# A change to a kernel

A Trainium2 kernel in raw Bass. Each change is traced through the code before it is run; then its result is given, and at the end why.

## The inputs

From the reference program:

~~~python
D_MODEL = 1024
BATCH = 1
SEQ = 512
DEPTH = 2
GRID_W = 64
CTX_LEN = 256
N_EVEN = (DEPTH + 1) // 2
N_ODD = DEPTH // 2
HEAD_DIM = 64
ATTN_HEADS = (D_MODEL // 2) // HEAD_DIM
ATTN_KV_HEADS = ATTN_HEADS // 4
ATTN_GROUP = ATTN_HEADS // ATTN_KV_HEADS
WINDOW = 128
ATTN_BLOCK = 128
ROPE_BASE = 10000.0
HGRN_EXPAND = 128
HGRN_WIDTH = D_MODEL // 2
HGRN_HEADS = HGRN_WIDTH // HGRN_EXPAND
HGRN_DK = HGRN_EXPAND
HGRN_DV = HGRN_EXPAND
CHUNK = 64
RET_HEADS = 4
RET_DK = D_MODEL // RET_HEADS
RET_DV = 2 * RET_DK
RET_BASE = 10000.0
FFN_HIDDEN = -(-8 * D_MODEL // (3 * 256)) * 256
A_Q = ATTN_HEADS * HEAD_DIM
A_KV = ATTN_KV_HEADS * HEAD_DIM
EVEN_PARTS = (('a_q', A_Q), ('a_k', A_KV), ('a_v', A_KV), ('b_q', HGRN_WIDTH), ('b_ff', HGRN_WIDTH),
              ('b_fb', HGRN_WIDTH), ('b_i', HGRN_WIDTH), ('b_g', HGRN_WIDTH))
EVEN_IN = A_Q + 2 * A_KV + 5 * HGRN_WIDTH
EVEN_OUT = A_Q + HGRN_HEADS * HGRN_DV
ODD_OUT = RET_HEADS * RET_DV
EPS = 1e-6
DEPTH_2 = 1
def setup_inputs(seed=0):
    out = dict(first_inputs(seed))
    for name, value in second_inputs(seed + 1).items():
        if name != "x":
            out[name + "_2"] = value
    return out
def setup_inputs(seed=0):
    import zlib
    import numpy as np
    out = dict(_drawn_inputs(seed))
    spreads = {}
    factors = {'norm_g': 4.55,
     'attn_qk_norm_g': 8.0,
     'attn_sink': 8.0,
     'hgrn_out_norm_g': 8.0,
     'hgrn_lb': 8.0,
     'norm_w_2': 7.304,
     'ada_b_2': 8.0,
     'a_log_2': 2.966,
     'dn_norm_w_2': 8.0,
     'final_norm_w_2': 2.786}
    for name, (base, spread) in spreads.items():
        noise = np.random.default_rng([zlib.crc32(name.encode()), seed]).standard_normal(out[name].shape)
        drawn = base * np.exp(spread * noise) if base else spread * noise
        out[name] = jnp.asarray(drawn.astype(out[name].dtype))
    for name, factor in factors.items():
        out[name] = (out[name] * factor).astype(out[name].dtype)
    return out
~~~

## The kernel

This version passes the check below. Parts that the changes do not touch are left out, as marked.

~~~python
from collections import namedtuple
from contextlib import ExitStack
import numpy as np
import concourse.bass as bass
from concourse import mybir
F32 = mybir.dt.float32
F32R = mybir.dt.float32r
U32 = mybir.dt.uint32
ALU = mybir.AluOpType
ACT = mybir.ActivationFunctionType
AX_X = mybir.AxisListType.X
P = 128
D = 1024
DC = D // P
# ... lines 15 to 19 left out
SLOT = 2048
# ... lines 21 to 24 left out
def constants():
# ... lines 26 to 53 left out
    out["restart"] = np.broadcast_to((np.arange(TOK) % 64 != 0).astype(f), (P, TOK)).copy()
# ... lines 55 to 109 left out
Tile = namedtuple("Tile", "job t kc words index units first_unit start")
Job = namedtuple("Job", "name x_hi x_lo units act dve ready", defaults=(None, None, None))
class Ring:
    def __init__(self, plan):
# ... lines 114 to 116 left out
        self.begun = False
# ... lines 118 to 120 left out
class Map:
    def __init__(self, first, end):
        self.free = [(first, end)]
    def take(self, size):
        for n, (a, b) in enumerate(self.free):
# ... lines 126 to 139 left out
        self.part = part
# ... lines 141 to 147 left out
def wait(eng, sem, count):
    if not isinstance(count, int) or count > 0:
        eng.wait_ge(sem, count)
def over_tiles(eng, n, body, peel=0, unrolled=False):
# ... lines 152 to 161 left out
    if pairs > first:
        with eng.Fori(first, pairs) as i:
# ... lines 164 to 167 left out
def program(nc, io):
# ... lines 169 to 175 left out
    with ExitStack() as top:
        def sem(name):
            return top.enter_context(nc.semaphore(name))
# ... lines 179 to 192 left out
        stage = sb(top, "stage", [P, 2, SLOT])
# ... lines 194 to 204 left out
        hi_ready = sem("weights_hi_ready")
        lo_ready = sem("weights_lo_ready")
# ... lines 207 to 209 left out
        def issue(sp, parity_of, t_expr, src, index, words):
            wait(sp, lo_ready, t_expr - 1)
            sp.dma_start(stage[:, parity_of, 0:words], src[bass.ds(index, 1)].rearrange("o p n -> p (o n)"))\
                .then_inc(w_landed[parity_of], 16)
        def issue_next(sp, upto_tile):
            while ring.issued < min(upto_tile, len(plan)):
                src, index, words = plan[ring.issued]
                issue(sp, ring.issued % 2, ring.issued, src, index, words)
                ring.issued += 1
        def issue_stage(sp, n):
            if ring.issued == ring.tile + 2 and n > 4:
                src, first, words = plan[ring.issued]
                base = ring.issued
                pairs = (n - 2) // 2
                with sp.Fori(0, pairs) as i:
                    for j in range(2):
                        issue(sp, (base + j) % 2, 2 * i + (base + j), src, 2 * i + (first + j), words)
                ring.issued += 2 * pairs
            issue_next(sp, ring.tile + n + 2)
        def landed(eng, t, parity):
# ... lines 230 to 232 left out
            if half is not None:
                eng.wait_ge(w_landed[slot], 16 * (first + half))
            else:
                eng.wait_ge(w_landed[slot], 8 * (t - parity) + 16 * first)
# ... lines 237 to 251 left out
        def linear(name, x_hi, x_lo, units, evac_act=None, evac_dve=None, source=None, ahead=False,
# ... lines 253 to 255 left out
            words = kc * nt
            units_of = units if callable(units) else lambda t: units
            U = len(units_of(0))
            c0 = ring.unit
            with ExitStack() as scope:
                if ring.buffers is None:
                    w_hi = sb(scope, f"{name}_w_hi", [P, 2, words], F32R)
                    w_lo = sb(scope, f"{name}_w_lo", [P, 2, words], F32R)
                else:
                    w_hi, w_lo = ring.buffers
                begun = ring.begun
                ring.begun = ahead
                next_words = ring.plan[ring.tile + n][2] if ahead else 0
                def slot_of(t_parity):
                    return (ring.tile + t_parity) % 2
                acc = psum(scope, f"{name}_acc", [P, 2, 2, 512])
                made = source(scope) if source else None
                def results(j):
                    return [acc[:, (c0 + j * U + u) % 2] for u in range(U)]
                def counts(t):
                    return lambda u: t * U + (c0 + u + 1)
                with stage_block() as block:
# ... lines 278 to 288 left out
                    def _(act):
                        def round_hi(t, j, size=words):
                            slot = landed(act, t, j)
                            if not isinstance(t, int) or t >= 2:
                                act.wait_ge(unit_done, (t - 1) * U + c0)
                            nc.scalar.copy(w_hi[:, slot, 0:size], stage[:, slot, 0:size]).then_inc(hi_ready, 1)
                        if not begun:
                            round_hi(0, 0)
                        if made:
                            made["act"](act)
                        def body(t, j, last):
                            if not last:
                                round_hi(t + 1, 1 - j)
                            elif ahead:
                                round_hi(n, n % 2, next_words)
# ... lines 304 to 309 left out
                    def _(pool):
                        def take_lo(t, j, size=words):
                            pool.wait_ge(hi_ready, t + (ring.split + 1))
                            if not isinstance(t, int) or t >= 2:
                                wait(pool, unit_done, (t - 1) * U + c0)
                            slot = slot_of(j)
                            nc.gpsimd.tensor_tensor(w_lo[:, slot, 0:size], stage[:, slot, 0:size],
                                                    w_hi[:, slot, 0:size].bitcast(F32), ALU.subtract)\
                                .then_inc(lo_ready, 1)
                        def body(t, j, last):
                            if not (begun and isinstance(t, int) and t == 0):
                                take_lo(t, j)
                        over_tiles(pool, n, body, peel=1 if begun else 0, unrolled=side is not None)
                        if ahead:
                            take_lo(n, n % 2, next_words)
                    @block.tensor
                    def _(pe):
                        if made and made["pe"]:
                            made["pe"](pe)
                        def body(t, j, last):
                            hi = w_hi[:, slot_of(j), 0:words].rearrange("p (k n) -> p k n", k=kc)
                            lo = w_lo[:, slot_of(j), 0:words].rearrange("p (k n) -> p k n", k=kc)
                            for u, unit in enumerate(units_of(t)):
                                out = acc[:, (c0 + j * U + u) % 2]
                                if not isinstance(t, int) or c0 + t * U + u >= 2:
                                    wait(pe, unit_free, t * U + (c0 + u - 1))
                                if u == 0:
                                    pe.wait_ge(hi_ready, t + (ring.split + 1))
                                for part in ("hi", "lo"):
                                    if part == "lo" and u == 0:
                                        pe.wait_ge(lo_ready, t + (ring.tile + 1))
                                    w = hi if part == "hi" else lo
                                    for k in range(kc):
                                        if made and made["ready"] and part == "hi" and u == 0 and isinstance(t, int) and t == 0:
                                            pe.wait_ge(made["ready"], made["first"] + k + 1)
                                        for xi, x in enumerate((x_hi, x_lo) if part == "hi" else (x_hi,)):
                                            begin = part == "hi" and k == 0 and xi == 0
                                            end = part == "lo" and k == kc - 1
                                            if unit[0] == "F":
                                                for b, (s, m) in enumerate(unit[2]):
                                                    mm = nc.tensor.matmul(out[0:min(P, nt), b, 0:m],
                                                                          w[:, k, unit[1]:unit[1] + min(P, nt)],
                                                                          x[:, k, s:s + m], start=begin, stop=end)
                                            else:
                                                mm = nc.tensor.matmul(out[:, 0, 0:unit[3]], x[:, k, unit[1]],
                                                                      w[:, k, unit[2]:unit[2] + unit[3]],
                                                                      start=begin, stop=end)
                                mm.then_inc(unit_done, 1)
                        over_tiles(pe, n, body, peel=1 if made else 0, unrolled=side is not None)
                    @block.vector
                    def _(dve):
                        if made:
                            made["dve"](dve)
                        def body(t, j, last):
                            if side is not None:
                                side["dve"](dve, t)
                            if evac_dve:
                                evac_dve(dve, t, j, counts(t), results(j))
                        if evac_dve or side is not None:
                            over_tiles(dve, n, body, unrolled=side is not None)
            ring.tile += n
            ring.split += n
            ring.unit += n * U
        def chain(jobs, acc, ahead=False):
            w_hi, w_lo = ring.buffers
            begun = ring.begun
            ring.begun = ahead
            tiles, starts, place = [], {}, 0
            for job in jobs:
                n, kc, nt = shapes[job.name]
                assert plan[ring.tile][0] is io["w_" + SHARED.get(job.name, (job.name, 0))[0]]
                starts[job.name] = []
                for t in range(n):
                    starts[job.name].append(place)
                    units = job.units(t) if callable(job.units) else job.units
                    tiles.append(Tile(job, t, kc, kc * nt, ring.tile, units, ring.unit, place))
                    place += 3 * kc * len(units)
                    ring.tile += 1
                    ring.unit += len(units)
                ring.split += n
            end = ring.tile
            following = plan[end][2] if ahead else 0
            def unit_end(w, u):
# ... lines 393 to 437 stand in the diff
                    hi = w_hi[:, w.index % 2, 0:w.words].rearrange("p (k n) -> p k n", k=kc)
                    lo = w_lo[:, w.index % 2, 0:w.words].rearrange("p (k n) -> p k n", k=kc)
                    x_hi, x_lo = w.job.x_hi, w.job.x_lo
                    place = w.start
                    for u, unit in enumerate(w.units):
                        out = acc[:, (w.first_unit + u) % 2, :]
                        yield place
                        pe.wait_ge(unit_free, w.first_unit + u - 1)
                        if u == 0:
                            pe.wait_ge(hi_ready, w.index + 1)
                        for part in ("hi", "lo"):
                            if part == "lo" and u == 0:
                                pe.wait_ge(lo_ready, w.index + 1)
                            weights = hi if part == "hi" else lo
                            for k in range(kc):
                                if w.job.ready and part == "hi" and u == 0 and w.t == 0:
                                    pe.wait_ge(w.job.ready[0], w.job.ready[1] + k + 1)
                                for xi, x in enumerate((x_hi, x_lo) if part == "hi" else (x_hi,)):
                                    begin = part == "hi" and k == 0 and xi == 0
                                    last = part == "lo" and k == kc - 1
                                    if unit[0] == "F":
                                        mm = nc.tensor.matmul(out[0:min(P, nt), 0:LAT],
                                                              weights[:, k, unit[1]:unit[1] + min(P, nt)],
                                                              x[:, k, :], start=begin, stop=last)
                                    else:
                                        mm = nc.tensor.matmul(out[:, 0:unit[3]], x[:, k, unit[1]],
                                                              weights[:, k, unit[2]:unit[2] + unit[3]],
                                                              start=begin, stop=last)
                                    if last:
                                        mm.then_inc(unit_done, 1)
                                    place += 1
                                    yield place
            return dict(sp=of_sp, act=of_act, dve=of_dve, pool=of_pool, pe=of_pe, starts=starts, end=place)
        def share_weight_buffers(scope):
            def drop():
                ring.buffers = None
            shared_scopes[0] += 1
            ring.buffers = [sb(scope, f"shared{shared_scopes[0]}_w_{part}", [P, 2, SLOT], F32R) for part in ("hi", "lo")]
            scope.callback(drop)
        shared_scopes = [0]
        ALL = [(0, LAT), (LAT, CTX)]
# ... lines 479 to 483 left out
        def norm_split(x_of, groups, hi, lo, inputs=(), scales=None, home=None):
# ... lines 485 to 489 left out
            def source(scope):
# ... lines 491 to 497 left out
                def of_act(act):
# ... lines 499 to 507 left out
                    for b, (s, m, _, _) in enumerate(groups):
# ... lines 509 to 517 left out
                def of_pe(pe):
                    for landed_sem, count in inputs:
                        pe.wait_ge(landed_sem, count)
                    for c in range(DC):
                        pe.wait_ge(S["squares"], done["squares"] + c + 1)
                        for b, (s, m, _, _) in enumerate(groups):
# ... lines 524 to 526 left out
                def of_dve(dve):
# ... lines 528 to 535 left out
                    def low(c):
                        dve.wait_ge(S["hi"], done["hi"] + c + 1)
                        for s, m, _, b in groups:
                            last = nc.vector.scalar_tensor_tensor(
                                lo[:, c, s:s + m], scaled[:, c % 2, s:s + m], b(c),
                                hi[:, c, s:s + m].bitcast(F32), ALU.add, ALU.subtract)
# ... lines 542 to 565 left out
        def cut(src, hi, lo, chunks):
            base = cut_done[0]
            cut_done[0] += chunks
            def source(scope):
                def of_act(act):
                    with act.Fori(0, chunks) as c:
                        nc.scalar.copy(hi[:, bass.ds(c, 1), :], src[:, bass.ds(c, 1), :]).then_inc(cut_sem["hi"], 1)
                def of_dve(dve):
                    with dve.Fori(0, chunks) as c:
                        dve.wait_ge(cut_sem["hi"], c + (base + 1))
                        nc.vector.tensor_tensor(lo[:, bass.ds(c, 1), :], src[:, bass.ds(c, 1), :],
                                                hi[:, bass.ds(c, 1), :].bitcast(F32), ALU.subtract)\
# ... lines 578 to 582 left out
        def feed_forward(layer, x_hi, x_lo, segs, residual, source, in_side=None, out_side=()):
# ... lines 584 to 586 left out
            for half in (0, 1):
                base = ffn_done[0]
                ffn_done[0] += HALF
                with ExitStack() as scope:
                    h_hi = sb(scope, f"ffn{layer}{half}_hi", [P, HALF, T], F32R)
                    h_lo = sb(scope, f"ffn{layer}{half}_lo", [P, HALF, T], F32R)
                    with ExitStack() as inner:
                        gate = sb(inner, f"ffn{layer}{half}_gate", [P, T])
                        hidden = sb(inner, f"ffn{layer}{half}_hidden", [P, T])
                        def evac_act(act, t, j, count, res):
                            act.wait_ge(unit_done, count(0))
                            for b, (s, m) in enumerate(segs):
# ... lines 599 to 601 left out
                            nc.scalar.copy(h_hi[:, bass.ds(t, 1), :], hidden[:].rearrange("p (o n) -> p o n", o=1))\
                                .then_inc(ffn_sem["hi"], 1)
                        def evac_dve(dve, t, j, count, res):
# ... lines 605 to 607 left out
                            for b, (s, m) in enumerate(segs):
# ... lines 609 to 612 left out
                            nc.vector.tensor_tensor(h_lo[:, bass.ds(t, 1), :],
                                                    hidden[:].rearrange("p (o n) -> p o n", o=1),
                                                    h_hi[:, bass.ds(t, 1), :].bitcast(F32), ALU.subtract)\
                                .then_inc(ffn_sem["lo"], 1)
                        linear(f"f{layer}i{half}", x_hi, x_lo, feature_units(segs), evac_act, evac_dve,
                               source if half == 0 else None, ahead=True, side=in_side(inner) if in_side and half == 0 else None)
                    with ExitStack() as inner:
                        side = out_side[half](inner) if out_side else None
                        linear(f"f{layer}o{half}", h_hi, h_lo, [("F", 0, segs)], None, residual, ahead=half == 0,
                               side=side)
            weights.close()
        def add_residual(segs, gates, per_tile):
            def evac(dve, t, j, count, res):
                for u in range(per_tile):
                    dve.wait_ge(unit_done, count(u))
                    for b, (s, m) in enumerate(segs):
                        c = t * per_tile + u
                        x = x_lat[:, bass.ds(c, 1), :] if s == 0 else x_ctx[0][:, bass.ds(c, 1), :]
                        x = x.rearrange("p o n -> p (o n)")
                        last = nc.vector.scalar_tensor_tensor(
                            x, res[u][:, b, 0:m], gates[b][:, bass.ds(c, 1)], x, ALU.mult, ALU.add)
                    last.then_inc(unit_free, 1)
            return evac
# ... lines 636 to 657 left out
        def modulation(tiles, conds, buffer, product):
            slots = buffer.shape[1]
            base, slot_base, conds_base = mod_begun["sums"], list(mod_begun["slots"]), mod_begun["conds"]
            mod_begun["sums"] += sum(len(whos) for _, _, whos in tiles)
            mod_begun["conds"] += 1
            for n in range(len(tiles)):
                mod_begun["slots"][n % slots] += 1
            def sums_before(n):
                return base + sum(len(whos) for _, _, whos in tiles[:n])
# ... lines 667 to 671 left out
            def load(sp, n):
                if n >= slots:
                    sp.wait_ge(mod_summed, sums_before(n - slots + 1))
                layer, m, _ = tiles[n]
                sp.dma_start(buffer[:, n % slots, :], io["w_mod"][48 * layer + m])\
                    .then_inc(slot_landed[n % slots], 16)
            def sum_up(dve, n):
                layer, m, whos = tiles[n]
# ... lines 680 to 682 left out
                for i, v in enumerate(whos):
# ... lines 684 to 711 left out
        BOTH = (0, 1)
# ... lines 713 to 735 left out
        def gates_and_next(scope):
            tiles = [t for c in range(DC) for t in ((0, 40 + c, BOTH), (1, c, BOTH), (1, DC + c, BOTH))]
            made = modulation(tiles, sb(scope, "conds_c", [P, 2, D])[:], sb(scope, "mod_slots_c", [P, 2, D]),
                              psum(scope, "mod_product_c", [P, D])[:])
            return made["spread"](0, len(tiles), DC, scale_mixer_1)
# ... lines 741 to 754 left out
        def copy_units(buf, first, per_tile=2, func=ACT.Identity):
            def evac(act, t, j, count, res):
                for u in range(per_tile):
                    act.wait_ge(unit_done, count(u))
                    width = buf.shape[2]
                    for b, s in enumerate(range(0, width, 512)):
                        m = min(512, width - s)
                        last = nc.scalar.activation(
                            buf[:, bass.ds(t * per_tile + (first + u), 1), s:s + m],
                            res[u][:, b:b + 1, 0:m], func)
                    last.then_inc(unit_free, 1)
            return evac
# ... lines 767 to 793 left out
        def attend(tag, blocks, heads, q_copies, out_copies, width, kb_max, cols_out, scale, lse=None):
# ... lines 795 to 797 left out
            with ExitStack() as scope:
# ... lines 799 to 811 left out
                def slot_of(h):
                    n = heads[h]["column"] // 64
                    return slice(n, n + 1)
                def before(i, h, lag):
                    return i * H + (H + max(h + 1 - lag, 0))
                def key_blocks(i, h):
                    return sum(k[1] for k in heads[h]["keys"](i)) // P
                with stage_block() as block:
                    @block.tensor
                    def _(pe):
                        def scores(i, h):
# ... lines 823 to 825 left out
                            for b, (_, m, rhs, _) in enumerate(heads[h]["keys"](i)):
# ... lines 827 to 836 left out
                        def mix_values(i, h):
# ... lines 838 to 842 left out
                            for b, v in enumerate(heads[h]["values"](i)):
# ... lines 844 to 870 left out
                    def _(dve):
                        def read_scores(i, h):
# ... lines 873 to 880 left out
                            for b, (s, m, _, mask) in enumerate(head["keys"](i)):
# ... lines 882 to 893 left out
                        with dve.Fori(0, blocks) as i:
# ... lines 895 to 905 left out
                            if lse is not None:
                                dve.wait_ge(S["log"], i + 2)
                                nc.vector.tensor_tensor(lse[:, bass.ds(i, 1), :].rearrange("p o h -> p (o h)"),
                                                        log_total[:], minus_max[:], ALU.subtract)\
                                    .then_inc(S["lse"], 1)
                    @block.scalar
                    def _(act):
# ... lines 913 to 918 left out
                        def copy_turned(i, h):
# ... lines 920 to 922 left out
                            nc.scalar.copy(probs[:, h % 2, 0:n], p_turned[:, 0:n]).then_inc(S["turned_read"], 1)
                        def copy_out(i):
                            act.wait_ge(S["out"], i + 1)
                            for dst, src in out_copies(i - 1, p_out):
                                last = nc.scalar.copy(dst, src)
                            last.then_inc(S["out_read"], 1)
                        def block_of_queries(i, first):
                            act.wait_ge(S["scores"], i * H + H)
                            for dst, src in q_copies(i):
                                last = nc.scalar.copy(dst, src)
# ... lines 933 to 970 left out
        def evac_akv(act, t, j, count, res):
            act.wait_ge(unit_done, count(0))
            nc.scalar.copy(qk[:, 4, 0:LAT], res[0][:, 0, :])
            nc.scalar.copy(qk[:, 4, LAT:TOK], res[0][:, 1, 0:CTX]).then_inc(unit_free, 1)
            for b in range(6):
                act.wait_ge(unit_done, count(1 + b))
                nc.scalar.copy(v_pad[:, b + 1 if b < 4 else b + 2, :], res[1 + b][:, 0, 0:P]).then_inc(unit_free, 1)
        linear("akv", n_hi, n_lo, [("F", 0, ALL)] + [("T", slice(b * P, (b + 1) * P), P, P) for b in range(6)],
               evac_akv, loads=[(axial[:], "axial", hn["tables"]), (rotT[:], "rotT", hn["tables"]),
                                (ones64[:], "ones64", hn["tables"]), (window[:], "window", window_ready)])
        with ExitStack() as scope:
# ... lines 982 to 988 left out
            with stage_block() as block:
# ... lines 990 to 1006 left out
                def _(act):
                    def copy_context(c):
                        act.wait_ge(hn["normed"], c + 1)
                        ctx = qk[:, c, LAT:TOK] if c < 4 else k_pad[:, 2 * P + LAT:2 * P + TOK]
                        nc.scalar.copy(ctx, unit[:, c % 2, LAT:TOK]).then_inc(hn["context"], 1)
# ... lines 1012 to 1069 left out
        with ExitStack() as scope:
# ... lines 1071 to 1079 left out
            def head_of(h, with_lat):
                g = h // 4
                half = slice(64 * g, 64 * g + 64)
# ... lines 1083 to 1109 left out
        def head_norm(tag, heads, per, width, out, gain=None, gate=None, within=False, each=None):
            S = counted_from(head_norm_sem, {})
            segs = [(s, min(512, width - s)) for s in range(0, width, 512)]
            def source(scope):
# ... lines 1114 to 1116 left out
                def of_act(act):
                    def root(h):
# ... lines 1119 to 1121 left out
                        for b, (s, m) in enumerate(segs):
# ... lines 1123 to 1135 left out
                def of_pe(pe):
                    for h in range(heads):
                        if h >= 2:
                            pe.wait_ge(S["root"], h - 1)
                        for j in range(per):
                            n = h * per + j
                            pe.wait_ge(S["squares"], n + 1)
                            for b, (s, m) in enumerate(segs):
# ... lines 1144 to 1193 left out
        linear("bq", n_hi, n_lo, feature_units(ALL), copy_units(q_silu, 0, func=ACT.Silu), ahead=True,
               side=mixer_mod["spread"](0, 6, 2))
        linear("bg", n_hi, n_lo, feature_units(ALL), copy_units(g_silu, 0, func=ACT.Silu), ahead=True,
               side=mixer_mod["spread"](6, 6, 2))
        linear("bf", n_hi, n_lo, feature_units(ALL), copy_units(keep, 0, func=ACT.Sigmoid), ahead=True,
               side=mixer_mod["spread"](12, 12, 4, scale_ffn))
        def token_units(blocks, nt=256):
            return [("T", slice(b * P, (b + 1) * P), 0, nt) for b in range(blocks)]
        def copy_token_units(buf, blocks, first=0):
            def evac(act, t, j, count, res):
                for b in range(blocks):
                    act.wait_ge(unit_done, count(b))
                    nc.scalar.copy(buf[:, first + b, bass.ds(t * 256, 256)], res[b][:, 0, 0:256]).then_inc(unit_free, 1)
            return evac
# ... lines 1208 to 1218 left out
        with ExitStack() as scope:
# ... lines 1220 to 1240 left out
            with stage_block() as block:
# ... lines 1242 to 1246 left out
                def _(dve):
# ... lines 1248 to 1250 left out
                    nc.vector.tensor_tensor(bound[:, 1, :], a, bound[:, 0, :], ALU.subtract)
                    nc.vector.tensor_tensor(bound[:, 2, :], b, bound[:, 0, :], ALU.subtract).then_inc(gs["top"], 1)
# ... lines 1253 to 1261 left out
                    def exponents(n):
# ... lines 1263 to 1266 left out
                        way = slice(None, None, 1 if d == 0 else -1)
# ... lines 1268 to 1273 left out
                        nc.vector.tensor_tensor(by_chunk(q_ref[:, x, :]), by_chunk(cum), at_chunk(cum, REF[d]),
                                                ALU.subtract)
                        nc.vector.tensor_tensor(by_chunk(k_end[:, x, :]), at_chunk(cum, LAST[d]), by_chunk(cum),
                                                ALU.subtract).then_inc(gs["dist"], 1)
# ... lines 1278 to 1283 left out
                    def mask_scores(n):
# ... lines 1285 to 1287 left out
                        for odd in range(2):
                            part = slice(64 * odd, 64 * odd + 64)
# ... lines 1290 to 1294 left out
                    def chain_states(n):
                        d = n % 2
                        dve.wait_ge(gs["kv"], n + 1)
                        for link, (a, b) in enumerate(zip(ORDER[d], ORDER[d][1:])):
# ... lines 1299 to 1320 left out
                def _(act):
# ... lines 1322 to 1338 left out
                    def copy_turned(n):
                        act.wait_ge(gs["turned"], n + 1)
                        wait(act, gs["kv"], n)
                        for odd in range(2):
                            part = slice(64 * odd, 64 * odd + 64)
                            last = nc.scalar.copy(k_end_tok[part, odd:CH:2, :],
                                                  p_turned[part, 0:TOK].rearrange("p (c n) -> p c n", n=P))
                        last.then_inc(gs["turned_read"], 1)
                    def copy_out(h):
                        act.wait_ge(gs["out"], h + 1)
                        nc.scalar.copy(mixed_0[:, 4 + h, :], p_out[:, 0:TOK]).then_inc(gs["out_read"], 1)
# ... lines 1350 to 1372 left out
                def _(pe):
# ... lines 1374 to 1380 left out
                    def score(n):
# ... lines 1382 to 1384 left out
                        for c in range(CH):
                            for half in range(2):
                                key = c * 64 + 32 * half
                                first, width = (0, 64) if half == d else (32 * half, 32)
                                part, col = slice(key % P, key % P + 32), (c // 2) * 64 + first
# ... lines 1390 to 1401 left out
                    def sum_out(h, half):
# ... lines 1403 to 1406 left out
                        for b in range(3 * half, 3 * half + 3):
# ... lines 1408 to 1411 left out
                            for c in (2 * b, 2 * b + 1):
                                tok = slice(c * 64, c * 64 + 64)
# ... lines 1414 to 1450 left out
        with ExitStack() as scope:
# ... lines 1452 to 1455 left out
            linear("ckv0", c_hi, c_lo, feature_units([(0, CTX)]), copy_units(k_ctx1, 0), source=norm_c, ahead=True)
# ... lines 1457 to 1467 left out
        with ExitStack() as scope:
# ... lines 1469 to 1475 left out
            def evac_rope(dve, t, j, count, res):
# ... lines 1477 to 1483 left out
                nc.vector.tensor_tensor(qk_ret[:, bass.ds(2 * t, 1), :].rearrange("p o n -> p (o n)"),
                                        part[:, 0, :], part[:, 3, :], ALU.subtract)
                nc.vector.tensor_tensor(qk_ret[:, bass.ds(2 * t + 1, 1), :].rearrange("p o n -> p (o n)"),
                                        part[:, 2, :], part[:, 1, :], ALU.add).then_inc(rope_turned, 1)
            linear("rqk", n1_hi, n1_lo, feature_units(ONLY_LAT), None, evac_rope, norm_d, ahead=True)
# ... lines 1489 to 1494 left out
        with ExitStack() as scope:
# ... lines 1496 to 1499 left out
            with stage_block() as block:
# ... lines 1501 to 1543 left out
                def _(act):
                    for h in range(RET_H):
                        act.wait_ge(rs["mixed"], (h + 1) * KB)
                        for e in range(4):
                            last = nc.scalar.copy(ret_out(h, e), p_mixed[:, e, :])
# ... lines 1549 to 1553 left out
        def gate_linear(name, x_hi, x_lo, buf, func, other=None, ahead=False, source=None):
# ... lines 1555 to 1557 left out
            with ExitStack() as scope:
# ... lines 1559 to 1576 left out
                linear(name, x_hi, x_lo, feature_units(ONLY_LAT), evac_act, evac_dve, source, ahead)
        weights = ExitStack()
        share_weight_buffers(weights)
        gate_linear("rg", n1_hi, n1_lo, qk_ret, ACT.Silu, ahead=True, source=ret_norm)
# ... lines 1581 to 1608 left out
        ba = sb(dn, "dn_beta_a", [P, NB, 16])
        upper = sb(dn, "upper", [P, P])
        levels = sb(dn, "levels", [P, 7, P])
        beta = sb(dn, "dn_beta", [P, NB, DN_H])
        g_tok = sb(dn, "dn_g", [P, NB, DN_H])
        g_cum = sb(dn, "dn_g_cum", [P, NB, DN_H])
        a_in = sb(dn, "dn_a_in", [P, NB, DN_H])
        a_abs = sb(dn, "dn_a_abs", [P, NB, DN_H])
        rate = sb(dn, "dn_rate", [P, DN_H])
        row_of = sb(dn, "delta_row_of", [P, 6, 8])
        roots = sb(dn, "delta_roots", [8, LAT])
        def two_of(name, shape):
            return [sb(dn, f"delta_{name}_{a}", shape) for a in range(2)]
        last_col, end_col, bg_col = (two_of(n, [P, NB]) for n in ("last_col", "end_col", "bg_col"))
        k_end_t = two_of("k_end", [P, LAT])
        (q_unit, k_unit, grow, low, high, k_beta, v_beta, join, inv, inv_t, half_t) = (
            two_of(n, [P, LAT]) for n in ("q_unit", "k_unit", "grow", "low", "high", "k_beta",
                                         "v_beta", "join", "inv", "inv_t", "half_t"))
        fresh = low
        state2 = two_of("state", [P, P])
        acc2 = psum(dn, "two_acc", [P, 2, 512])
        banks = [[psum(dn, f"delta_p{a}{b}", [P, LAT]) for b in range(3)] for a in range(2)]
        dc = {k: sem("dn_" + k) for k in ("rows", "turned", "columns", "tables", "softplus", "g", "cum",
                                          "ready", "gate", "gate_read")}
        d = {k: sem("delta_" + k) for k in (
            "squares", "sums", "roots", "rstd", "unit", "spread", "last", "distances", "exps", "grown", "bg",
            "norms", "turned", "tokens", "grams", "kq", "masked", "lower", "eye", "join", "half", "half_read", "step",
            "next", "solved", "solved_read", "seen", "written", "fresh", "stored", "out", "out_read", "y_norms",
            "y_scaled", "y_done")}
        norm_f = norm_split(
            x_only, [(0, LAT, lambda c: scale_2[:, c:c + 1], lambda c: ada[:, c:c + 1])], t_hi, t_lo,
            home=(nc.alloc_sbuf_tensor_at("norm_f_squares", [P, 2, LAT], F32, offset=places["delta_high_0"]),
                  nc.alloc_sbuf_tensor_at("norm_f_rstd", [P, LAT], F32, offset=places["delta_join_0"]),
                  banks[0][0][:].rearrange("p (o n) -> p o n", o=1)))(dn)
        def conv_unit(pair):
            def evac(dve, t, u, done, out):
                n = 6 * pair + 2 * t + u
                first = SMALL["conv"][0] + 4 * (2 * (pair + 4 * t) + u)
                def tap(k):
                    return small[:, first + k:first + k + 1]
                dve.wait_ge(unit_done, done)
# ... lines 1650 to 1655 stand in the diff
                dve.wait_ge(conv_sem, 4 * n + 4)
                dve.wait_ge(unit_free, done - 1)
                dve.sem_inc(unit_free, 1)
            return evac
# ... lines 1660 to 1665 stand in the diff
                    act.wait_ge(d["unit"], 2 * (pair - 1))
                nc.scalar.activation(qkv[pair % 2][:, 2 * t + u, :], conv[:, n % 2, :], ACT.Silu).then_inc(silu_sem, 1)
            return evac
        def z_unit(pair):
            def evac(act, t, u, done, out):
                act.wait_ge(unit_done, done)
                wait(act, dc["gate_read"], 2 * (pair - 1) + u + 1)
                nc.scalar.activation(z_gate[:, u, :], out, ACT.Silu).then_inc(dc["gate"], 1)
                act.wait_ge(dc["gate"], 2 * pair + u + 1)
                act.wait_ge(unit_free, done - 1)
                act.sem_inc(unit_free, 1)
            return evac
        def t_gate_unit(act, t, u, done, out):
            act.wait_ge(unit_done, done)
            if t == 0 and u == 0:
                act.wait_ge(d["turned"], 6)
                act.wait_ge(d["unit"], 6)
            nc.scalar.activation(t_gate[:, 2 * t + u, :], out, ACT.Silu).then_inc(unit_free, 1)
        def ba_unit(act, t, u, done, out):
            act.wait_ge(unit_done, done)
            nc.scalar.copy(ba_rows[:], out[0:2 * DN_H, :]).then_inc(dc["rows"], 1)
            act.wait_ge(dc["rows"], 1)
            act.sem_inc(unit_free, 1)
        LAT_UNITS = feature_units(ONLY_LAT)
        jobs = [Job("dba", t_hi, t_lo, [("F", 0, ONLY_LAT)], act=ba_unit, ready=(norm_f["ready"], norm_f["first"])),
                Job("dqkv0", t_hi, t_lo, LAT_UNITS, act=silu_unit(0), dve=conv_unit(0))]
        for pair in range(3):
            jobs += [Job(f"dqkv{pair + 1}", t_hi, t_lo, LAT_UNITS, act=silu_unit(pair + 1), dve=conv_unit(pair + 1)),
                     Job(f"dz{pair}", t_hi, t_lo, LAT_UNITS, act=z_unit(pair))]
        jobs += [Job("dz3", t_hi, t_lo, LAT_UNITS, act=z_unit(3)), Job("tz", t_hi, t_lo, LAT_UNITS, act=t_gate_unit)]
        line = chain(jobs, acc2, ahead=True)
        STEPS = [("spread", 10), ("sums", 6), ("norms", 24), ("turned", 12), ("grams", 12), ("kq", 8), ("y_norms", 4),
                 ("half0", 10)]
        for m in range(1, 7):
            STEPS += [(f"half{m}", 5), (f"full{m}", 5)]
        STEPS += [("solved", 6), ("written0", 8)]
        for c in range(1, NB):
            STEPS += [(f"seen{c}", 6), (f"written{c}", 5)]
        weight, total_weight = {}, 0
        for step, w in STEPS:
            total_weight += w
            weight[step] = total_weight
        LAST = 40
        span = (line["end"] - LAST - 24 - 144) / 4
        def place(pair, step):
            if pair < 4:
                return 24 + 144 + span * (pair + weight[step] / total_weight)
            return line["end"] - LAST + {"sums": 12, "y_norms": 36}[step]
# ... lines 1714 to 1727 left out
        with stage_block() as block:
# ... lines 1729 to 1736 left out
            def _(act):
# ... lines 1738 to 1750 left out
                def finish(pair):
                    for a in range(2):
                        act.wait_ge(d["out"], 2 * pair + a + 1)
                        nc.scalar.activation(half_t[a][:], banks[a][2][:], ACT.Square)
                        nc.scalar.copy(y_a[:, 2 * pair + a, :], banks[a][2][:]).then_inc(d["out_read"], 1)
                for p in range(DN_H // 2):
# ... lines 1757 to 1772 left out
                    for m in range(1, 7):
                        more.upto(place(p, f"half{m}"))
                        for a in range(2):
                            act.wait_ge(d["half"], 14 * p + 2 * m + a + 1)
                            nc.scalar.copy(half_t[a][:], banks[a][0][:]).then_inc(d["half_read"], 1)
                    more.upto(place(p, "solved"))
                    for a in range(2):
                        act.wait_ge(d["solved"], 2 * p + a + 1)
                        nc.scalar.copy(half_t[a][:], banks[a][0][:])
                        nc.scalar.copy(join[a][:], banks[a][1][:]).then_inc(d["solved_read"], 1)
# ... lines 1783 to 1789 left out
            def _(dve):
# ... lines 1791 to 1817 left out
                for p in range(DN_H // 2):
                    more.upto(place(p, "spread"))
                    for a in range(2):
                        h, spread = 2 * p + a, banks[a][2]
                        dve.wait_ge(d["spread"], h + 1)
                        nc.vector.tensor_copy(last_col[a][:], spread[:, P - 1:LAT:P]).then_inc(d["last"], 1)
                        for c in range(NB):
                            nc.vector.tensor_scalar(ch(low[a], c), ch(spread, c), g_cum[:, c, h:h + 1], 0.0,
                                                    ALU.subtract, ALU.max)
                            nc.vector.tensor_scalar(ch(high[a], c), ch(spread, c), g_cum[:, c, h:h + 1], 0.0,
                                                    ALU.subtract, ALU.min)
                        dve.wait_ge(d["last"], h + 1)
                        nc.vector.tensor_tensor(end_col[a][:], last_col[a][:], g_cum[:, :, h], ALU.subtract)\
# ... lines 1831 to 1865 left out
                    for m in range(7):
                        more.upto(place(p, f"full{m}" if m else "half0"))
                        for a in range(2):
# ... lines 1869 to 1871 left out
                            else:
                                dve.wait_ge(d["step"], 12 * p + 2 * (m - 1) + a + 1)
                            if m < 6:
                                nc.vector.tensor_tensor(inv[a][:], inv[a][:], banks[a][1][:] if m else join[a][:],
                                                        ALU.subtract)
                            nc.vector.tensor_tensor(inv_t[a][:], inv_t[a][:], banks[a][2 if m else 0][:], ALU.subtract)\
                                .then_inc(d["next"], 1)
                    for c in range(NB):
                        more.upto(place(p, f"seen{c}" if c else "solved"))
                        for a in range(2):
                            if c:
                                dve.wait_ge(d["seen"], 6 * p + 2 * (c - 1) + a + 1)
                                nc.vector.tensor_tensor(ch(fresh[a], c), ch(half_t[a], c), banks[a][0][:, 0:P], ALU.subtract)\
# ... lines 1885 to 1932 left out
            def _(pe):
# ... lines 1934 to 1946 left out
                def sums(p):
# ... lines 1948 to 1951 left out
                    for n, (j, squares) in enumerate(rows):
# ... lines 1953 to 1967 left out
                def full_step(p, m, a):
# ... lines 1969 to 1974 left out
                    mm.then_inc(d["step"], 1)
# ... lines 1976 to 2068 left out
        with ExitStack() as scope:
# ... lines 2070 to 2072 left out
            linear("pa", m_hi, m_lo, feature_units(ONLY_LAT), copy_units(y_a, 0), source=delta_cut, ahead=True)
# ... lines 2074 to 2095 left out
        def evac_tqk(act, t, j, count, res):
            for u in range(2):
                act.wait_ge(unit_done, count(u))
                nc.scalar.copy(qk_t[:, bass.ds(2 * t + u, 1), P:P + LAT], res[u][:, 0:1, :]).then_inc(unit_free, 1)
        def value_units(t):
            return [("T", slice(b * P, (b + 1) * P) if t == 0 else slice(b, LAT, 4), 0, 256) for b in range(4)]
        weights = ExitStack()
        share_weight_buffers(weights)
        linear("tqk", t_hi, t_lo, feature_units(ONLY_LAT), evac_tqk, ahead=True)
# ... lines 2105 to 2108 left out
        def dilated_head(h):
            g, c = h // 4, h // 2
            cols64 = slice(64 * h, 64 * h + 64)
# ... lines 2112 to 2120 left out
        def dilated_queries(i):
            copies = []
            for half in range(2):
                part = slice(64 * half, 64 * half + 64)
# ... lines 2125 to 2135 left out
        with ExitStack() as scope:
# ... lines 2137 to 2143 left out
            with stage_block() as block:
# ... lines 2145 to 2166 left out
                def _(dve):
# ... lines 2168 to 2177 left out
                    nc.vector.tensor_tensor(logs[:], logs[:], over_groups(top_log[:]), ALU.subtract)\
# ... lines 2179 to 2201 left out
        with ExitStack() as scope:
# ... lines 2203 to 2205 left out
            linear("pb", m_hi, m_lo, feature_units(ONLY_LAT), copy_units(y_proj, 0), source=dilated_cut, ahead=True)
        gate_linear("gb", t_hi, t_lo, y_proj, ACT.Sigmoid, y_a, ahead=True)
# ... lines 2208 to 2240 left out
def layout(inp):
# ... lines 2242 to 2248 left out
    def tiles(w, nt=256):
# ... lines 2250 to 2270 left out
    out["w_aq"], out["w_akv"] = tiles(wq), tiles(w[:, 512:768])
    out["w_bq"], out["w_bf"] = tiles(w[:, 768:1280]), tiles(w[:, 1280:2304])
    out["w_bi"], out["w_bg"] = tiles(w[:, 2304:2816]), tiles(w[:, 2816:3328])
    w = f["even_w_out"][0]
    wa = w[0:512].reshape(2, 4, 64, D).transpose(1, 0, 2, 3).reshape(512, D)
    out["w_eo"] = tiles(np.concatenate([wa, w[512:]], axis=0))
    for layer in (0, 1):
# ... lines 2278 to 2280 left out
        for half in (0, 1):
            out[f"w_f{layer}i{half}"] = w[half * HALF:(half + 1) * HALF]
            out[f"w_f{layer}o{half}"] = tiles(wo[half], P)
    w = f["odd_w_in"][0]
    out["w_rqk"], out["w_rv"] = tiles(w[:, 0:2048]), tiles(w[:, 2048:4096])
    wg = w[:, 4096:].reshape(D, RET_H, 2, 256).transpose(0, 2, 1, 3).reshape(D, 2048)
    out["w_rg"] = tiles(wg)
    wo = f["odd_w_out"][0].reshape(RET_H, 2, 256, D).transpose(1, 0, 2, 3).reshape(2048, D)
    out["w_ro"] = tiles(wo, P)
    w = f["w_in_2"][0]
    qkv_tiles = [pair + 4 * part for pair in range(4) for part in range(3)]
    out["w_dqkv"] = tiles(w[:, 0:3072])[qkv_tiles]
    out["w_dz"], out["w_dba"] = tiles(w[:, 3072:4096]), tiles(w[:, 4096:4112], 16)
    out["w_tqk"], out["w_tv"], out["w_tz"] = tiles(w[:, 4112:5648]), tiles(w[:, 5648:6416]), tiles(w[:, 6416:7184])
    out["w_ga"], out["w_gb"] = tiles(w[:, 7184:8208]), tiles(w[:, 8208:9232])
    out["w_pa"], out["w_pb"], out["w_wo"] = tiles(f["w_proj_a_2"][0]), tiles(f["w_proj_b_2"][0]), tiles(f["w_out_2"][0])
    return out
def kernel(**inputs):
    import concourse.bacc as bacc
    from concourse.bass_utils import run_bass_kernel_spmd
# ... lines 2301 to 2308 left out
~~~

## The check

Each version is built for the chip and then run in the instruction-level simulator with its race detector on. The run must end, and the outputs must be finite and agree with the reference within bounds. A version can fail by a data race, a semaphore race, a deadlock, NaN or inf, wrong values, a read of memory that it has not written, or a refusal by the build. The simulator fills memory that was never written with NaN and refuses most reads of bytes that still belong to an earlier tile.

## Change 1, to the kernel above

~~~diff
--- before.py
+++ after.py
@@ -393,45 +393,54 @@
                 return w.start + 3 * w.kc * (u + 1)
             def of_sp(sp):
                 issue_next(sp, min(end + 2, len(plan)))
-            def round_hi(act, index, words, units_before):
+            def parts_of(words, n):
+                n = n if words > 512 else 1
+                return [slice(words * i // n, words * (i + 1) // n) for i in range(n)]
+            def round_hi(act, index, words, units_before, start):
                 act.wait_ge(w_landed[index % 2], 16 * (index // 2 + 1))
                 act.wait_ge(unit_done, units_before)
-                nc.scalar.copy(w_hi[:, index % 2, 0:words], stage[:, index % 2, 0:words]).then_inc(hi_ready, 1)
-            def take_lo(pool, index, words, units_before):
+                for i, part in enumerate(parts_of(words, 2)):
+                    yield start + 4 * i
+                    last = nc.scalar.copy(w_hi[:, index % 2, part], stage[:, index % 2, part])
+                last.then_inc(hi_ready, 1)
+            def take_lo(pool, index, words, units_before, start):
                 pool.wait_ge(hi_ready, index + 1)
                 pool.wait_ge(unit_done, units_before)
-                nc.gpsimd.tensor_tensor(w_lo[:, index % 2, 0:words], stage[:, index % 2, 0:words],
-                                        w_hi[:, index % 2, 0:words].bitcast(F32), ALU.subtract).then_inc(lo_ready, 1)
+                for i, part in enumerate(parts_of(words, 4)):
+                    yield start + 7 * i
+                    last = nc.gpsimd.tensor_tensor(w_lo[:, index % 2, part], stage[:, index % 2, part],
+                                                   w_hi[:, index % 2, part].bitcast(F32), ALU.subtract)
+                last.then_inc(lo_ready, 1)
+            def next_tile(i):
+                if i < 0:
+                    return tiles[0].index, tiles[0].words, tiles[0].first_unit, -1
+                w = tiles[i]
+                return w.index + 1, tiles[i + 1].words if i + 1 < len(tiles) else following, w.first_unit, w.start
+            def to_split():
+                return range(0 if begun else -1, len(tiles) if ahead else len(tiles) - 1)
+            def evac(of, eng, w, u):
+                steps = of(eng, w.t, u, w.first_unit + u + 1, acc[:, (w.first_unit + u) % 2, :])
+                for step in steps or ():
+                    yield unit_end(w, u) + step
             def of_act(act):
-                yield -1
-                if not begun:
-                    round_hi(act, tiles[0].index, tiles[0].words, tiles[0].first_unit)
-                for i, w in enumerate(tiles):
-                    yield w.start
-                    if i + 1 < len(tiles):
-                        round_hi(act, w.index + 1, tiles[i + 1].words, w.first_unit)
-                    elif ahead:
-                        round_hi(act, w.index + 1, following, w.first_unit)
-                    for u in range(len(w.units)):
-                        if w.job.act:
-                            yield unit_end(w, u)
-                            w.job.act(act, w.t, u, w.first_unit + u + 1, acc[:, (w.first_unit + u) % 2, :])
+                for i in range(-1, len(tiles)):
+                    if i in to_split():
+                        yield tiles[i].start if i >= 0 else -1
+                        yield from round_hi(act, *next_tile(i))
+                    if i >= 0 and tiles[i].job.act:
+                        for u in range(len(tiles[i].units)):
+                            yield unit_end(tiles[i], u)
+                            yield from evac(tiles[i].job.act, act, tiles[i], u)
             def of_dve(dve):
                 for w in tiles:
                     for u in range(len(w.units)):
                         if w.job.dve:
                             yield unit_end(w, u)
-                            w.job.dve(dve, w.t, u, w.first_unit + u + 1, acc[:, (w.first_unit + u) % 2, :])
+                            yield from evac(w.job.dve, dve, w, u)
             def of_pool(pool):
-                yield -1
-                if not begun:
-                    take_lo(pool, tiles[0].index, tiles[0].words, tiles[0].first_unit)
-                for i, w in enumerate(tiles):
-                    yield w.start
-                    if i + 1 < len(tiles):
-                        take_lo(pool, w.index + 1, tiles[i + 1].words, w.first_unit)
-                    elif ahead:
-                        take_lo(pool, w.index + 1, following, w.first_unit)
+                for i in to_split():
+                    yield tiles[i].start + 6 if i >= 0 else -1
+                    yield from take_lo(pool, *next_tile(i))
             def of_pe(pe):
                 for w in tiles:
                     kc, nt = w.kc, w.words // w.kc
@@ -1650,6 +1659,7 @@
                 wait(dve, silu_sem, n - 1)
                 nc.vector.tensor_scalar(conv[:, n % 2, :], out, tap(3), None, ALU.mult).then_inc(conv_sem, 1)
                 for lag in (1, 2, 3):
+                    yield 3 * lag
                     dve.wait_ge(conv_sem, 4 * n + lag)
                     nc.vector.scalar_tensor_tensor(conv[:, n % 2, lag:], out[:, 0:LAT - lag], tap(3 - lag),
                                                    conv[:, n % 2, lag:], ALU.mult, ALU.add).then_inc(conv_sem, 1)
@@ -1660,6 +1670,7 @@
         def silu_unit(pair):
             def evac(act, t, u, done, out):
                 n = 6 * pair + 2 * t + u
+                yield 16
                 act.wait_ge(conv_sem, 4 * n + 4)
                 if pair >= 2:
                     act.wait_ge(d["turned"], 2 * (pair - 1))
~~~

### Trace

1. The diff, hunk by hunk.
 - Chain: `parts_of` is new. `round_hi` and `take_lo` become generators that cut one tile into 2 or 4 instructions over `stage`, `w_hi`, `w_lo`, with one increment of `hi_ready` or `lo_ready`.
 - Chain: `next_tile` and `to_split` choose which tile is split; `evac` drives evacuators that may yield. `of_act`, `of_dve` and `of_pool` are rewritten on these, and the Pool places move to start+6.
 - `conv_unit`: `yield 3 * lag` before each later tap (conv, `conv_sem`).
 - `silu_unit`: `yield 16` before its waits.

2. `parts_of`. For 2048 words and n=2 the slices are 0:1024 and 1024:2048. For n=4 they are 0:512, 512:1024, 1024:1536 and 1536:2048. The `dba` tile has 8*16=128 words, so n becomes 1 and the slice is 0:128. Every word is covered once, at offsets aligned to 4 bytes.

3. `next_tile` and `to_split`. With `begun`, the range is 0..len-1 when `ahead`. For i=0 it returns `tiles[0].index + 1`, the words of tile 1, `tiles[0].first_unit` and its start; for the last i it returns `following`. Without `begun`, i=-1 gives `tiles[0].index` and its own words. These equal the removed calls argument by argument; the leading `yield -1` remains only where a tile is split there.

4. Does a single increment cover both Act copies? `last.then_inc(hi_ready, 1)` sits on the second. The Trainium skill describes the ScalarE queue as strict FIFO, which by itself speaks of issue. The passing `copy_turned` writes two halves of `k_end_tok` and increments only on the last, so the checker already accepts this form. The four Pool pieces write disjoint columns and none reads another's output. In the Trainium skill's GPSIMD page, each core starts the next instruction after finishing its own share, and an instruction completes only when all eight cores' writes have drained. The last piece's increment therefore stands for the earlier ones.

5. Slot reuse. For tile index 3 (slot 1), the Act waits `w_landed[1]` >= 32 and `unit_done` >= first unit of tile 2, meaning tile 1's units are finished. Both waits come before the first piece, and a later yield cannot undo a monotone count. Pool waits `hi_ready` >= 4, after the second copy. PE waits `hi_ready` 4 and `lo_ready` 4 before reading. SP's refill waits `lo_ready` >= t-1, so `stage` stays until the fourth Pool piece is done. Old waits removed: none.

6. Convolution. Before its second instruction comes `dve.wait_ge(conv_sem, 4 * n + lag)`, still after the yield, so the read of `conv[:, n % 2]` follows the previous tap. Other DVE work may fall between; could it disturb `out`? The acc2 bank is freed only by the closing `sem_inc(unit_free, 1)`, after `conv_sem` 4n+4, and PE's unit k waits `unit_free` for unit k-2. Overwriting a conv slot waits `silu_sem` >= n-1, that is, silu n-2. Both guards remain.

7. `steps or ()`: `z_unit`, `t_gate_unit` and `ba_unit` return None and run at the call. The two generator evacuators emit nothing at the call and all of it when iterated. No instruction is lost. The `unit_free` increments of `conv_unit` and `z_unit` keep their `done - 1` chain.

8. Places, for deadlock. A full tile is 48 places, `dba` is 24. Tile 1 (`dqkv0`, t=0) spans 24..72; the chain totals 24+576+192+144=936. A conv finishes at unit_end+9, silu follows at +16, and PE reuses the bank at +24. The order is consistent.

9. Is silu too late for delta work? span = (936-40-168)/4 = 182. Pair 0's final v unit runs at 168+16=184. Pair 0's `spread` is at 177 and `sums` at 183, just before it, but the q and k units were activated by 120+16=136. The `turned` step is at 217, after v. Pair 3: the last silu is at 712, and its base is 714. Consumers printed here are not overtaken.

10. Act order after a silu. The second unit's silu stands at the next tile's start+16, so `round_hi` at nominal start and start+4 is emitted only past +16. PE needs that tile at start+48, which is met. Pool, however, waits `hi_ready` from start+6. Could Act side work in start+6..start+16 depend on Pool side work queued behind that wait? For tile start 168 the window is 174..184 and holds `spread` and `sums`; for 408 it is 414..424 and holds `kq` at 418. A cycle would need Pool delta work there feeding Act. The Pool body of this block is left out. The printed Act work (`half`, `solved`, `finish`) waits on PE semaphores, and no printed line shows Pool between. The question remains open, without a demonstrated cycle.

11. Tail. The last tile's `ahead` split has Act pieces at 888 and 892 and Pool at 894, 901, 908, 915, all before 936. The following stage's waits count one increment per tile, as before.

12. Weighing. No race, lost increment, bad slice or unwritten read appears. The riskiest new access is the four-piece `w_lo` write, closed by `last.then_inc(lo_ready, 1)` and PE's `lo_ready` wait. The remaining danger is a queue cycle through the shifted Pool and Act places, which the printed lines do not produce. The forecast is a pass, with deadlock as the alternative.

Verdict before the run: it passes the check (chance of passing: 70 in 100).

### Result

The version passed the check. It also gave the right result on a Trainium2 chip.

## Why change 1 passed

A near version read memory that it had not written, or went out of bounds:

~~~text
RuntimeError: Attempt to read data for sbuf tensor shared7_w_hi_14498 (id: 144) accessed memory that's potentially conflicting with
  - ffn11_hi_13734 (line 185, 
~~~

From that version to this one:

~~~diff
--- before.py
+++ after.py
@@ -395,5 +395,6 @@
                 issue_next(sp, min(end + 2, len(plan)))
             def parts_of(words, n):
-                return [slice(words * i // n, words * (i + 1) // n) for i in range(n if words > 512 else 1)]
+                n = n if words > 512 else 1
+                return [slice(words * i // n, words * (i + 1) // n) for i in range(n)]
             def round_hi(act, index, words, units_before, start):
                 act.wait_ge(w_landed[index % 2], 16 * (index // 2 + 1))
@@ -1670,4 +1671,5 @@
             def evac(act, t, u, done, out):
                 n = 6 * pair + 2 * t + u
+                yield 16
                 act.wait_ge(conv_sem, 4 * n + 4)
                 if pair >= 2:
~~~

The easiest place to break is the narrow `dba` tile. `w_dba` is cut at width 16, so its tile is 8*16 = 128 words, below the 512 threshold. `n = n if words > 512 else 1` sets the divisor as well as the count, so `parts_of(128, 2)` and `parts_of(128, 4)` both return 0:128.

The near version limited only the range and still divided by n. There `round_hi` would write 0:64 of `w_hi`, and `take_lo` 0:32 of `w_lo`, and each would still increment its semaphore once. PE reads `hi` as eight groups of 16 words, so k = 4 to 7 lie in 64:128, which that split never wrote. The message names `shared7_w_hi` over bytes of `ffn11_hi`. That fits: a fresh buffer laid over freed FFN storage. The second FFN half passes `ahead=half == 0`, so `begun` is false and the chain itself splits this first tile. The reading instruction is not named; the PE matmul at k = 4 is likely, since the single Pool piece reads only 0:32.

The other difference, `yield 16`, only moves a silu, and the `round_hi` pieces that stand behind it, among the Act instructions. The rule comes from the code: the pieces must cover every word that one increment announces. The check refuses most reads of bytes that still belong to an earlier tile.

The trace in hindsight. Step 2 decided it: it ran the 128-word case and found that "n becomes 1 and the slice is 0:128", the exact point where the near version failed. Step 11 is false in its Pool places: `next_tile` returns `w.start`, not the start+6 of the outer yield, so `take_lo` yields 888, 895, 902 and 909, and the first piece is emitted at 894 only because of that outer yield. All still lie before 936, so its conclusion holds. Recounted and sound: chain end 24+576+192+144 = 936, span 728/4 = 182, pair 0 `sums` at 183, `turned` at 217, last silu 712 against base 714, `kq` at 418. Step 12 ranked the four-piece `w_lo` write as riskiest, though the small tile's coverage was the fragile spot. Step 10 left a queue cycle open because the Pool body is left out; the pass settles that no deadlock arises as built and run. Step 4's reading of Pool completion rested partly on inference from the core rules; the simulator run does not settle that for the chip.

To carry over. When an instruction is split into pieces with a threshold for small sizes, run the smallest tile through the slicing formula and check that the divisor drops to 1 together with the piece count, so that the pieces cover every word the single increment announces.
